# A change to a kernel

A Trainium2 kernel in Tile. Each change is traced through the code before it is run; then its result is given, and at the end why.

## The inputs

From the reference program:

~~~python
D_MODEL = 2048
BATCH = 1
SEQ = 256
DEPTH = 1
HEAD_DIM = 128
N_MIX_HEADS = D_MODEL // HEAD_DIM
A_HEADS = N_MIX_HEADS // 4
B_HEADS = (N_MIX_HEADS - A_HEADS) // 2
C_HEADS = N_MIX_HEADS - A_HEADS - B_HEADS
A_DK = HEAD_DIM
A_DV = HEAD_DIM
A_W = A_HEADS * A_DK
B_W = B_HEADS * HEAD_DIM
C_W = C_HEADS * HEAD_DIM
MIX_W = A_W + B_W + C_W
IN_SPLITS = [A_W, A_W, A_W, A_W, B_W, B_W, B_W, B_HEADS, C_W, C_W, C_W]
IN_COLS = sum(IN_SPLITS)
A_CHUNK = 64
B_Q_BLOCK = 128
C_BLOCK = 256
C_TOPK = 3
C_Q_BLOCK = 64
D_FF = 5632
CONV_W = 3
PLE_DIM = 256
EPS = 1e-6
TINY = 1e-30
NEG = -1e30
MIX_WIDTH = D_MODEL
SB_HEADS = 8
SB_HEAD_DIM = 128
SB_WIDTH = SB_HEADS * SB_HEAD_DIM
SB_BLOCK = 128
SSD_HEADS = 16
SSD_HEAD_DIM = 64
SSD_WIDTH = SSD_HEADS * SSD_HEAD_DIM
SSD_GROUPS = 2
SSD_STATE = 128
SSD_CONV = 4
SSD_CHUNK = 128
SSD_CONV_DIM = SSD_WIDTH + 2 * SSD_GROUPS * SSD_STATE
IN_PROJ_DIM = 3 * SB_WIDTH + SSD_WIDTH + SSD_CONV_DIM + SSD_HEADS
PEER_HEADS = 8
def setup_inputs(seed=0):
    out = dict(first_inputs(seed))
    for name, value in second_inputs(seed + 1).items():
        if name != "x":
            out[name + "_2"] = value
    return out
def setup_inputs(seed=0):
    import zlib
    import numpy as np
    out = dict(_drawn_inputs(seed))
    spreads = {}
    factors = {'attn_norm': 3.446,
     'fox_bf': 3.882,
     'hgrn_onorm': 7.961,
     'fox_qnorm': 8.0,
     'fox_knorm': 8.0,
     'moba_qnorm': 8.0,
     'moba_knorm': 8.0,
     'ffn_norm': 3.72,
     'conv_b': 8.0,
     'ple_norm': 64.0,
     'attn_norm_2': 3.591,
     'sb_q_norm_2': 24.406,
     'sb_k_norm_2': 21.863,
     'conv_b_2': 27.152,
     'd_skip_2': 64.0,
     'sb_out_norm_2': 50.224,
     'ssd_out_norm_2': 54.624,
     'ffn_norm_2': 64.0}
    for name, (base, spread) in spreads.items():
        noise = np.random.default_rng([zlib.crc32(name.encode()), seed]).standard_normal(out[name].shape)
        drawn = base * np.exp(spread * noise) if base else spread * noise
        out[name] = __import__('jax').numpy.asarray(drawn.astype(out[name].dtype))
    for name, factor in factors.items():
        out[name] = (out[name] * factor).astype(out[name].dtype)
    return out
~~~

## The kernel

This version passes the check below. Parts that the changes do not touch are left out, as marked.

~~~python
import math
from contextlib import ExitStack
import numpy as np
import concourse.bass as bass
import concourse.tile as tile
from concourse import mybir
from concourse._compat import with_exitstack
F32 = mybir.dt.float32
F32R = mybir.dt.float32r
U32 = mybir.dt.uint32
AF = mybir.ActivationFunctionType
ALU = mybir.AluOpType
AX = mybir.AxisListType
PSUM = bass.MemoryType.PSUM
DRAM = bass.MemoryType.DRAM
P = 128
S = 256
D = 2048
KD = D // P
HD = 128
A_H, B_H, C_H = 4, 6, 6
FF = 5632
NFG = FF // 512
PLE = 256
SB_H = 8
SSD_H = 16
SSD_P = 64
CONV2 = 1536
PK_H = 8
NKEYS = 128
TOPK = 16
NEXP = NKEYS * NKEYS
NEG_ = NEXP // 512
EPS = 1e-6
SCALE = HD ** -0.5
LN_EXP = "natural_log_exp_and_others"
BIG_NEG = -3.0e38
VECS = [
# ... lines 39 to 44 left out
VOFF = {}
# ... lines 46 to 49 left out
NVEC = _o
ROWS = [("fox_bf", 6), ("dt_bias", 16), ("a_log", 16), ("d_skip", 16), ("lb", 512)]
ROFF = {}
# ... lines 53 to 56 left out
NROW = _o
def _mm_consts():
# ... lines 59 to 70 left out
    iota = np.tile(np.arange(P, dtype=np.float32), (P, 1))
# ... lines 72 to 82 left out
C_IDENT, C_TRIU, C_GT, C_ONES, C_CMASK, C_DIST, C_SBM, C_IOTA, C_END = 0, 128, 256, 384, 512, 896, 1280, 1664, 1792
def _slabs(w, width, kc=4):
    k, n = w.shape
    a = w.reshape(k // (kc * P), kc, P, n // width, width).transpose(3, 0, 2, 1, 4)
    return np.ascontiguousarray(a).reshape(n // width, k // (kc * P), P, kc * width)
def _layout(inp):
# ... lines 89 to 122 left out
    xbc = w[:, xo: xo + CONV2]
    dt = w[:, xo + CONV2:]
    o["w_in2_x"] = _slabs(xbc[:, : 3 * 384], 384)
    o["w_in2_d"] = _slabs(np.concatenate([xbc[:, 3 * 384:], dt], 1), 400)
    cols = []
    for h in range(SB_H):
# ... lines 129 to 145 left out
    o["rows"] = np.ascontiguousarray(np.concatenate(rows))[None, :]
    o["consts"], o["hgt"], o["hgm"] = _mm_consts()
    return o
class _Job:
    def __init__(self, w, kc, n, x, start, stop, evac, pool_lo=False, before=None, pre=None):
        self.w, self.kc, self.n, self.x = w, kc, n, x
        self.start, self.stop, self.evac, self.pool_lo = start, stop, evac, pool_lo
        self.before, self.pre, self.load, self.cuts = before, pre, None, 1
        self.raw = None
@with_exitstack
def tile_kernel(ctx: ExitStack, tc: tile.TileContext, T, out, stop=None):
    nc = tc.nc
    ctx.enter_context(tc.manual_schedule())
    act, dve, pool, pe = nc.scalar, nc.vector, nc.gpsimd, nc.tensor
    cpool = ctx.enter_context(tc.tile_pool(name="cpool", bufs=1))
    wpool = ctx.enter_context(tc.tile_pool(name="wpool", bufs=1))
    mmps = ctx.enter_context(tc.tile_pool(name="mmps", bufs=4, space=PSUM))
    auxps = ctx.enter_context(tc.tile_pool(name="auxps", bufs=4, space=PSUM))
    dpool = ctx.enter_context(tc.tile_pool(name="dpool", bufs=1, space=DRAM))
    xpool = {"A": ctx.enter_context(tc.tile_pool(name="xpa", bufs=1))}
    xb = ExitStack()
    xpool["B"] = xb.enter_context(tc.tile_pool(name="xpb", bufs=1))
    act.preload_act_table_set(LN_EXP)
    uid = [0]
    def nm(s):
        uid[0] += 1
        return f"{s}_{uid[0]}"
    def aux():
        return auxps.tile([P, 512], F32, tag="aux", name=nm("aux"))
    xTin = [None] * 4
    h = cpool.tile([P, 2, D], F32, name="h")
    vecs = cpool.tile([P, NVEC], F32, name="vecs")
    cst = cpool.tile([P, C_SBM], F32, name="cst")
    rows = cpool.tile([P, NROW - 512], F32, name="rows")
    nc.sync.dma_start(vecs, T["vecs"])
    ident = cst[:, C_IDENT:C_IDENT + P]
    triu = cst[:, C_TRIU:C_TRIU + P]
    gt = cst[:, C_GT:C_GT + P]
    ones = cst[:, C_ONES:C_ONES + P]
    triu_ones = cst[:, C_TRIU:C_ONES + P]
    cmask = cst[:, C_CMASK:C_CMASK + 384]
    dist = cst[:, C_DIST:C_DIST + 384]
    def vec(name, i=0):
        off = VOFF[name][0] + i
        return vecs[:, off:off + 1]
    def row(name):
        off, w = ROFF[name]
        return rows[:, off:off + w]
    small = lambda n, tag, pool_=None: (pool_ or cpool).tile([P, n], F32, tag=tag, name=nm(tag), bufs=1 if pool_ else 2)
    active = []
    def spawn(g):
        def later():
            yield
            yield from g
        active.append(later())
    def pump():
        for g in list(active):
            try:
                next(g)
            except StopIteration:
                active.remove(g)
    def drain():
        n = 0
        while active:
            pump()
            n += 1
            assert n < 10000
    X = {}
    pk = {}
    LS = 3
    def run_jobs(jobs):
# ... lines 217 to 222 left out
        def load(upto):
            while loaded[0] <= upto and loaded[0] < len(order):
                j = order[loaded[0]]
                j.raw = wpool.tile([P, 2048], F32, tag="raw", name=nm("raw"), bufs=3)
                if j.load is not None:
                    j.load()
                for a in range(j.cuts):
                    m = j.kc * j.n // j.cuts
                    nc.sync.dma_start(j.raw[:, a * m:(a + 1) * m], j.w[:, a * m:(a + 1) * m])
                j.idx = loaded[0]
                loaded[0] += 1
        sp = {}
        def split(s):
            j, u = units[s]
            if u == 0:
                load(order.index(j) + 2)
                if j.pre is not None:
                    j.pre()
            n = 2 * j.n
            src = j.raw[:, u * n:(u + 1) * n]
            wh = wpool.tile([P, 1024], F32R, tag="wh", name=nm("wh"), bufs=4)
            wl = wpool.tile([P, 1024], F32R, tag="wl", name=nm("wl"), bufs=4)
            act.copy(wh[:, :n], src)
            on_pool = j.pool_lo and (pk.get("phase", 0) < 2 or (pk["phase"] == 2 and s % 2))
            (pool if on_pool else dve).tensor_tensor(wl[:, :n], src, wh[:, :n].bitcast(F32), op=ALU.subtract)
            sp[s] = (wh, wl)
# ... lines 249 to 251 left out
        for s, (j, u) in enumerate(units):
            if s + LS < len(units):
                split(s + LS)
            if u == 0 and j.before is not None:
                j.before()
            k = 0
            while j.x not in X:
                pump()
                k += 1
# ... lines 261 to 264 left out
            if u == 0 and j.start:
                ps = [mmps.tile([P, 512], F32, tag="mm", name=nm("mm")) for _ in range(2)]
# ... lines 267 to 280 left out
    def rstd_gen(ss, n, inv_n, tag):
# ... lines 282 to 285 left out
        yield
        act.activation(y, v, AF.Ln)
        act.activation(y, y, AF.Exp, scale=-0.5)
        yield
# ... lines 290 to 294 left out
    def xt_tiles(name, j):
        hi = xpool[name[0]].tile([P, 4, S], F32R, tag=f"{name[0]}hi{j}", name=nm(name + "hi"))
        lo = xpool[name[0]].tile([P, 4, S], F32R, tag=f"{name[0]}lo{j}", name=nm(name + "lo"))
        return hi, lo
    def split_hi(hi, src, gain=None):
        if gain is None:
            act.copy(hi, src)
        else:
            act.activation(hi, src, AF.Copy, scale=gain)
    def split_lo(lo, hi, src, gain=None):
        if gain is None:
            dve.tensor_tensor(lo, src, hi.bitcast(F32), op=ALU.subtract)
        else:
            dve.scalar_tensor_tensor(lo, src, gain, hi.bitcast(F32), op0=ALU.mult, op1=ALU.subtract)
    def split_gen(parts):
        for hi, lo, src, gain in parts:
            split_hi(hi, src, gain)
        yield
        for hi, lo, src, gain in parts:
            split_lo(lo, hi, src, gain)
    def prep_gen(name, j, gain):
# ... lines 316 to 326 left out
        yield
        yield from split_gen([(hi[:, k, :], lo[:, k, :], pss[k // 2][:, (k % 2) * S:(k % 2 + 1) * S],
                               vec(gain, 4 * j + k)) for k in range(4)])
        X[name, j] = (hi, lo)
    class Norm:
        def __init__(self, tag, parts, n):
            self.ss = cpool.tile([P, 2, parts], F32, tag="nss", name=nm("nss"), bufs=2)
            self.parts, self.n, self.tag = parts, n, tag
            self.r = None
        def part(self, t, i, src):
            junk = cpool.tile([P, 512], mybir.dt.bfloat16, tag="junk", name=nm("junk"), bufs=1)
            act.activation(junk[:, : src.shape[-1]], src, AF.Square, accum_out=self.ss[:, t, i:i + 1])
        def finish(self):
            tot = small(2, "ntot")
            dve.tensor_reduce(tot, self.ss, axis=AX.X, op=ALU.add)
            r = cpool.tile([P, 2], F32, tag="nr", name=nm("nr"), bufs=3)
            y = yield from rstd_gen(tot, 2, 1.0 / self.n, "nm")
            dve.tensor_copy(r, y)
            self.r = r
    def jobs_linear(w, n_tiles, ks, width, x, evac, order=None, **kw):
        js = []
        for n in (order or range(n_tiles)):
            cb = evac(n)
            for i, k in enumerate(ks):
                js.append(_Job(w(n, k), 4, width(n), (x, k), i == 0, i == len(ks) - 1, cb, **kw))
        return js
    def add_to_h(n, extra=None, scale=None):
        def cb(t, ps):
            hs = h[:, t, n * 512:(n + 1) * 512]
            if scale is None:
                dve.tensor_tensor(hs, ps, hs, op=ALU.add)
            else:
                k = 0
                while scale() is None:
                    pump()
                    k += 1
                    assert k < 1000
                dve.scalar_tensor_tensor(hs, ps, scale()[:, t:t + 1], hs, op0=ALU.mult, op1=ALU.add)
            if extra is not None:
                extra(t, hs)
        return cb
    def h_ready(norm, name, gain, n, parts=4):
        def f(t, hs):
            norm().part(t, n, hs)
            if t == 1:
                spawn(prep_gen(name, n, gain))
                if n == 3:
                    spawn(norm().finish())
        return f
    jobs = []
    phase = ExitStack()
    def new_phase(name, bufs=1):
        phase.close()
        return phase.enter_context(tc.tile_pool(name=name, bufs=bufs))
    mp = new_phase("mix1")
    def s2():
        return mp.tile([P, 512], F32, tag="s2", name=nm("s2"), bufs=7)
    xraw = [mp.tile([P, 1024], F32, tag=("proj", "proj", "proj", "hgZ")[j], name=nm("xraw"), bufs=(3, 3, 3, 1)[j])
            for j in range(4)]
    def first_load(j):
        return lambda: nc.sync.dma_start(xraw[j], T["xT"][j])
    def first_x(j):
        def f():
            hi, lo = xt_tiles("A1", j)
            for _ in split_gen([(hi[:, k, :], lo[:, k, :], xraw[j][:, k * S:(k + 1) * S], vec("attn_norm", 4 * j + k))
                                for k in range(4)]):
                pass
            X["A1", j] = (hi, lo)
        return f
    fox = {"turn": 0}
    hgt = mp.tile([P, 9 * P], F32R, name="hgt")
    hgm = mp.tile([P, 7 * P], F32, name="hgm")
    lb = mp.tile([P, 512], F32, name="lb")
    omlb = mp.tile([P, 512], F32, name="omlb")
    foxgq = cpool.tile([P, 3], F32, name="foxgq")
    norm1 = Norm("n1", 4, D)
    def setup_gen():
        sts = [s2()[:, :384] for _ in range(3)]
        yield
        yield
        nc.sync.dma_start(cst, T["consts"][:, :C_SBM])
        nc.sync.dma_start(rows, T["rows"][:, : NROW - 512].to_broadcast([P, NROW - 512]))
        nc.sync.dma_start(lb, T["rows"][:, NROW - 512:].to_broadcast([P, 512]))
        for i in range(3):
            nc.sync.dma_start(sts[i], T["hgt"][:, i * 384:(i + 1) * 384])
        nc.sync.dma_start(hgm, T["hgm"])
        for i, nme in enumerate(("fox_qnorm", "moba_qnorm", "sb_q_norm_2")):
            dve.tensor_scalar(foxgq[:, i:i + 1], vec(nme), SCALE, None, op0=ALU.mult)
        for _ in range(4):
            yield
        e = s2()
        r_ = s2()
        pool.tensor_tensor(e, lb, lb, op=ALU.subtract)
        for t in range(2):
            for i in range(4):
                norm1.part(t, i, h[:, t, i * 512:(i + 1) * 512])
            yield
            if t == 0:
                act.activation(e, e, AF.Exp)
                act.activation(r_, e, AF.Ln)
                act.activation(r_, r_, AF.Exp, scale=-1.0)
        pool.tensor_tensor(e, e, r_, op=ALU.mult)
        pool.tensor_tensor(lb, e, e, op=ALU.subtract)
        yield from norm1.finish()
        yield
        dve.tensor_scalar(omlb, lb, -1.0, 1.0, op0=ALU.mult, op1=ALU.add)
        for i in range(3):
            act.copy(hgt[:, i * 384:(i + 1) * 384], sts[i])
        fox["ready"] = True
    active.append(setup_gen())
    oT = [xt_tiles("B1", j) for j in range(4)]
    oT_left = [4] * 4
    def oT_done(c):
        j = c // 4
        oT_left[j] -= 1
        if not oT_left[j]:
            X["B1", j] = oT[j]
    def hgrn_gen(hd, pr):
        q3 = lambda a: a.rearrange("p (t c) -> p t c", t=2)
        while "ready" not in fox:
            yield
        e = mp.tile([P, 2, 384], F32, tag="s3", name=nm("hge"), bufs=2)
        r = mp.tile([P, 2, 384], F32, tag="s3", name=nm("hgr"), bufs=2)
        dve.tensor_scalar(e, pr[:, :, :384], -1.0, 80.0, op0=ALU.mult, op1=ALU.min)
        yield
        act.activation(e, e, AF.Exp)
        act.activation(r, e, AF.Ln, bias=1.0)
        act.activation(r, r, AF.Exp, scale=-1.0)
        yield
        kf = q3(s2())
        k, f = kf[:, :, :P], kf[:, :, P:]
        ml = omlb[:, None, hd * P:(hd + 1) * P].to_broadcast([P, 2, P])
        ll = lb[:, None, hd * P:(hd + 1) * P].to_broadcast([P, 2, P])
        pool.tensor_tensor(f, r[:, :, 256:], ml, op=ALU.mult)
        pool.tensor_tensor(f, f, ll, op=ALU.add)
        yield
        sq = mp.tile([P, 2, P], F32, tag="hgq", name=nm("hgq"), bufs=1)
        sg = mp.tile([P, 2, P], F32, tag="hgg", name=nm("hgg"), bufs=3)
        pool.tensor_tensor(k, e[:, :, 256:], r[:, :, 256:], op=ALU.mult)
        pool.tensor_tensor(k, k, ml, op=ALU.mult)
        fab = q3(s2())
        dve.tensor_scalar(fab[:, :, :P], f, 2.0 ** -60, None, op0=ALU.max)
        dve.tensor_scalar(fab[:, :, P:], f, 2.0 ** 60, 1.0, op0=ALU.mult, op1=ALU.min)
        yield
        act.activation(fab, fab, AF.Ln)
        pool.tensor_tensor(sq, pr[:, :, :P], r[:, :, :P], op=ALU.mult)
        pool.tensor_tensor(sg, pr[:, :, P:S], r[:, :, P:S], op=ALU.mult)
        yield
        g_ = q3(s2())
        g, qk = g_[:, :, :P], g_[:, :, P:]
        dve.scalar_tensor_tensor(g, fab[:, :, P:], math.log(1e-30) + 60 * math.log(2.0), fab[:, :, :P],
# ... lines 478 to 480 left out
        gh = mp.tile([P, 2, P], F32R, tag="gh", name=nm("gh"), bufs=1)
        gl = mp.tile([P, 2, P], F32R, tag="gl", name=nm("gl"), bufs=1)
        act.copy(gh, g)
        diag = small(2, "hgd")
        dve.tensor_reduce(diag, qk, axis=AX.X, op=ALU.add)
        yield
        dve.tensor_tensor(gl, g, gh.bitcast(F32), op=ALU.subtract)
        while fox["turn"] != hd:
            yield
        tp = aux()
        for t in range(2):
            pe.transpose(tp[:, t * P:(t + 1) * P], sq[:, t, :], ident)
            pe.transpose(tp[:, S + t * P:S + (t + 1) * P], k[:, t, :], ident)
        yield
        qkT = s2()
        act.copy(qkT, tp)
        def expo(t):
            pp = []
            for half in range(2):
                pt = aux()
                segs = ((0, 0, 512),) if half == 0 else ((0, 512, 512),) if t == 0 else ((0, 512, 384), (384, 1024, 128))
                for d_, o_, w_ in segs:
                    pe.matmul(pt[:, d_:d_ + w_], gh[:, t, :], hgt[:, o_:o_ + w_], start=True, stop=False)
                    pe.matmul(pt[:, d_:d_ + w_], gl[:, t, :], hgt[:, o_:o_ + w_], start=False, stop=True)
                pp.append(pt)
            return pp
        Z = mp.tile([P, 8, S], F32, tag="hgZ", name=nm("Z"), bufs=1)
        for t in range(2):
            pp = expo(t)
            yield
            for half in range(2):
                act.activation(Z[:, 4 * half:4 * half + 4, t * P:(t + 1) * P],
                               pp[half].rearrange("p (l c) -> p l c", l=4), AF.Exp)
        yield
        for lev in range(8):
# ... lines 516 to 521 left out
            if lev in (3, 7):
                yield
        at = q3(s2())
        A = [at[:, 0, :P], at[:, 0, P:]]
        cross = at[:, 1, :P]
        for t in range(2):
# ... lines 528 to 535 left out
            M = mp.tile([P, 7, P], F32, tag="hgM", name=nm("M"), bufs=1)
# ... lines 537 to 541 left out
            dve.tensor_reduce(A[t], M.rearrange("p l c -> p c l"), axis=AX.X, op=ALU.add)
        fox["turn"] += 1
        yield
        yield
# ... lines 546 to 550 left out
        yield
        oo = q3(s2())
        o, o2 = oo[:, :, :P], oo[:, :, P:]
        for t in range(2):
# ... lines 555 to 560 left out
        dve.tensor_reduce(ss, o2, axis=AX.X, op=ALU.add)
        rs = yield from rstd_gen(ss, 2, 1.0 / P, "hg")
        for t in range(2):
            dve.scalar_tensor_tensor(o2[:, t], o[:, t], rs[:, t:t + 1], sg[:, t, :], op0=ALU.mult, op1=ALU.mult)
# ... lines 565 to 568 left out
        yield
        hi, lo = oT[hd // 4]
        yield from split_gen([(hi[:, hd % 4, :], lo[:, hd % 4, :], tp[:, :S], vec("hgrn_onorm"))])
        oT_done(hd)
    slopes = np.exp2(-8.0 * np.arange(1, C_H + 1, dtype=np.float32) / np.float32(C_H)).astype(np.float32)
    def fox_prep(pr):
        z = mp.tile([P, 2, 6], F32, name="fz")
        a = mp.tile([P, 2, 6], F32, name="fa")
        lf = mp.tile([P, 2, 6], F32, name="flf")
        nlf = mp.tile([P, 2, 6], F32, name="fnlf")
        fq = mp.tile([P, 2, 6], F32, name="fq")
        dve.tensor_tensor(z, pr[:, :, 384:390], row("fox_bf")[:, None, :].to_broadcast([P, 2, 6]), op=ALU.add)
        act.activation(a, z, AF.Abs)
        act.activation(a, a, AF.Exp, scale=-1.0)
        act.activation(a, a, AF.Ln, bias=1.0)
        dve.scalar_tensor_tensor(lf, z, 0.0, a, op0=ALU.min, op1=ALU.subtract)
        dve.tensor_scalar(nlf, lf, -1.0, None, op0=ALU.mult)
# ... lines 586 to 616 left out
    def attn_gen(c, pr, kind, hd):
        isf = kind == "fox"
        gq = foxgq[:, 0:1] if isf else foxgq[:, 1:2]
        qkT = yield from qk_gen(pr, s2, gq, vec(kind + "_knorm"))
        while isf and "fq" not in fox:
            yield
        lg = aux()
        pe.matmul(lg[:, 0:P], qkT[:, 0:P], qkT[:, S:S + P], start=True, stop=not isf)
        if isf:
            nlf = fox["nlf"]
            n0 = nlf[:, 0, hd:hd + 1].to_broadcast([P, P])
            n1 = nlf[:, 1, hd:hd + 1].to_broadcast([P, P])
            pe.matmul(lg[:, 0:P], n0, triu, start=False, stop=True)
        pe.matmul(lg[:, P:384], qkT[:, P:S], qkT[:, S:], start=True, stop=not isf)
        if isf:
            pe.matmul(lg[:, P:S], n0, triu, start=False, stop=False)
# ... lines 633 to 635 left out
        L = s2()
        rng = ((0, P), (P, 384))
        if isf:
            for t, (a, b) in enumerate(rng):
                dve.scalar_tensor_tensor(L[:, a:b], lg[:, a:b], fox["fq"][:, t, hd:hd + 1], cmask[:, a:b],
                                         op0=ALU.add, op1=ALU.add)
        else:
            dve.scalar_tensor_tensor(L[:, :384], dist, -float(slopes[hd]), lg[:, :384], op0=ALU.mult, op1=ALU.add)
        nmx = small(2, "atm")
        for t, (a, b) in enumerate(rng):
            dve.tensor_reduce(nmx[:, t:t + 1], L[:, a:b], axis=AX.X, op=ALU.max, negate=True)
        yield
        sm = small(2, "ats")
        for t, (a, b) in enumerate(rng):
            act.activation(L[:, a:b], L[:, a:b], AF.Exp, bias=nmx[:, t:t + 1], accum_out=sm[:, t:t + 1])
        yield
        rsm = small(2, "atr")
        dve.reciprocal(rsm, sm)
        for t, (a, b) in enumerate(rng):
            dve.tensor_scalar(L[:, a:b], L[:, a:b], rsm[:, t:t + 1], None, op0=ALU.mult)
        yield
# ... lines 657 to 660 left out
        yield
        wT = s2()
        act.copy(wT[:, :384], tp[:, :384])
        yield
# ... lines 665 to 669 left out
        hi, lo = oT[c // 4]
        yield from split_gen([(hi[:, c % 4, :], lo[:, c % 4, :], po[:, :S], None)])
        oT_done(c)
    def w_in_evac(width, spawner):
        box = {}
        def out_of(t, ps):
            act.activation(box["p"][:, t, :width], ps[:, :width], AF.Copy, scale=norm1.r[:, t:t + 1])
        def late():
            while norm1.r is None:
                yield
            for t in range(2):
                out_of(t, box[t])
            spawner(box["p"])
        def cb(t, ps):
            if t == 0:
                box["p"] = mp.tile([P, 2, 512], F32, tag="proj", name=nm("proj"), bufs=3)
            if norm1.r is None:
                box[t] = ps
                if t == 1:
                    spawn(late())
                return
            out_of(t, ps)
            if t == 1:
                spawner(box["p"])
        return cb
    def sp_hg(n):
        return w_in_evac(512, lambda pr: spawn(hgrn_gen(n, pr)))
    def sp_f0(n):
        def f(pr):
            spawn(fox_prep(pr))
            spawn(attn_gen(4, pr, "fox", 0))
        return w_in_evac(390, f)
    def sp_c(n):
        if n < 5:
            return w_in_evac(384, lambda pr: spawn(attn_gen(5 + n, pr, "fox", n + 1)))
        return w_in_evac(384, lambda pr: spawn(attn_gen(5 + n, pr, "moba", n - 5)))
    jobs = []
    jobs += jobs_linear(lambda n, k: T["w_in_a"][n, k], 4, range(4), lambda n: 512, "A1", sp_hg)
    for j in range(4):
        jobs[j].pre, jobs[j].load = first_x(j), first_load(j)
    for t in range(2):
        jobs[4 + t].load = lambda t=t: nc.sync.dma_start(h[:, t], T["x"][:, t])
    jobs[0].cuts = 2
    jobs += jobs_linear(lambda n, k: T["w_in_b"][n, k], 1, range(4), lambda n: 390, "A1", sp_f0)
    jobs += jobs_linear(lambda n, k: T["w_in_c"][n, k], 11, range(4), lambda n: 384, "A1", sp_c)
    wo = lambda n, k: T["w_out"][n, k]
    norm2 = []
    def get2():
        if not norm2:
            norm2.append(Norm("n2", 4, D))
        return norm2[0]
    jobs += jobs_linear(wo, 4, range(3), lambda n: 512, "B1", lambda n: add_to_h(n))
    jobs += jobs_linear(wo, 4, [3], lambda n: 512, "B1",
                        lambda n: add_to_h(n, h_ready(get2, "A2", "ffn_norm", n)))
    if stop == "mix1":
        run_jobs(jobs)
        drain()
        nc.sync.dma_start(out, h)
        phase.close()
        xb.close()
        return
    fb = {}
    def open_ffn():
        fb["pool"] = new_phase("ffn")
        act.preload_act_table_set("gelu_apprx_tanh") if False else None
    ACTT = {}
    def ffn_gen(g, pg, pu):
        fp = fb["pool"]
        hi = fp.tile([P, 4, S], F32R, tag="fhi", name=nm("fhi"), bufs=3)
        lo = fp.tile([P, 4, S], F32R, tag="flo", name=nm("flo"), bufs=3)
        for q in range(2):
# ... lines 741 to 747 left out
            a = fp.tile([P, 2, S], F32, tag="fa", name=nm("fa"), bufs=2)
            for kk in range(2):
                cc = 4 * g + 2 * q + kk
                z = tg[:, kk * S:(kk + 1) * S]
                act.activation(a[:, kk, :], z, AF.Identity, scale=vec("conv_w2", cc), bias=vec("conv_b", cc))
            yield
            for kk in range(2):
# ... lines 755 to 763 left out
            b = fp.tile([P, 2, S], F32, tag="fb", name=nm("fb"), bufs=2)
            dve.tensor_tensor(b.rearrange("p k s -> p (k s)"), a.rearrange("p k s -> p (k s)"), tu, op=ALU.mult)
            yield
            yield from split_gen([(hi[:, 2 * q:2 * q + 2, :], lo[:, 2 * q:2 * q + 2, :], b, None)])
        X["F", g] = (hi, lo)
    def ffn_evac(g, which):
        def cb(t, ps):
            if t == 0:
                fb[g, which] = fb["pool"].tile([P, 2, 512], F32, tag="f" + which, name=nm("f" + which), bufs=2)
            act.activation(fb[g, which][:, t, :], ps, AF.Copy, scale=get2().r[:, t:t + 1])
            if t == 1 and which == "u":
                spawn(ffn_gen(g, fb.pop((g, "g")), fb.pop((g, "u"))))
        return cb
    def ffn_down(g):
        last = g == NFG - 1
        js = []
        for n in range(4):
            cb = add_to_h(n, h_ready(get3, "B2", "ple_norm", n)) if last else add_to_h(n)
            js.append(_Job(T["w_down"][n, g], 4, 512, ("F", g), True, True, cb))
        return js
    norm3 = []
    def get3():
        if not norm3:
            norm3.append(Norm("n3", 4, D))
        return norm3[0]
    first = len(jobs)
    for g in range(NFG):
        for which, w in (("g", "w_gate"), ("u", "w_up")):
            for k in range(4):
                jobs.append(_Job(T[w][g, k], 4, 512, ("A2", k), k == 0, k == 3, ffn_evac(g, which)))
        if g > 1:
            jobs += ffn_down(g - 2)
    jobs += ffn_down(NFG - 2) + ffn_down(NFG - 1)
    jobs[first].before = open_ffn
    if stop == "ffn":
        run_jobs(jobs)
        drain()
        nc.sync.dma_start(out, h)
        phase.close()
        xb.close()
        return
    def open_ple():
        fb["pool"] = new_phase("ple")
        pp = fb["pool"]
        pt = pp.tile([P, 2, S], F32, name="pTr")
        act.dma_start(pt, T["pT"])
        hi = pp.tile([P, 2, S], F32R, name="phi")
        lo = pp.tile([P, 2, S], F32R, name="plo")
        act.copy(hi, pt)
        dve.tensor_tensor(lo, pt, hi.bitcast(F32), op=ALU.subtract)
        X["p", 0] = (hi, lo)
    norm4 = []
    def get4():
        if not norm4:
            norm4.append(Norm("n4", 4, D))
        return norm4[0]
    def ple_gate(n):
        def cb(t, ps):
            if t == 0:
                fb["sig"] = fb["pool"].tile([P, 2, 512], F32, tag="sig", name=nm("sig"), bufs=2)
            act.activation(fb["sig"][:, t, :], ps, AF.Sigmoid, scale=get3().r[:, t:t + 1])
        return cb
    def ple_proj(n, name="A3", gain="attn_norm_2"):
        ready = h_ready(get4, name, gain, n)
        def cb(t, ps):
            sg = fb["sig"][:, t, :]
            dve.tensor_tensor(sg, sg, ps, op=ALU.mult)
            hs = h[:, t, n * 512:(n + 1) * 512]
            pool.tensor_tensor(hs, hs, sg, op=ALU.add)
            ready(t, hs)
        return cb
    first = len(jobs)
    for n in range(4):
        for k in range(4):
            jobs.append(_Job(T["w_ple_gate"][n, k], 4, 512, ("B2", k), k == 0, k == 3, ple_gate(n)))
        jobs.append(_Job(T["w_ple_proj"][n, 0], 2, 512, ("p", 0), True, True, ple_proj(n)))
    jobs[first].before = open_ple
    if stop == "block1":
        run_jobs(jobs)
        drain()
        nc.sync.dma_start(out, h)
        phase.close()
        xb.close()
        return
    m2 = {}
    def open_mix2():
        mp = fb["pool"] = new_phase("mix2")
        act.preload_act_table_set(LN_EXP)
        m2["sbm"] = mp.tile([P, 384], F32, name="sbm")
        act.dma_start(m2["sbm"], T["consts"][:, C_SBM:C_IOTA])
        m2["xs"] = mp.tile([P, 2, 1024], F32, name="xs")
        m2["y"] = mp.tile([P, 2, 1024], F32, name="y")
        m2["bc"] = mp.tile([P, 4, S], F32, name="bc")
        m2["btok"] = mp.tile([P, 2, P], F32, name="btok")
        m2["cbm"] = mp.tile([P, 4, P], F32, name="cbm")
        m2["ass"] = mp.tile([P, 2, SB_H], F32, name="ass")
        m2["dt"] = mp.tile([P, 2, SSD_H], F32, name="dt")
        m2["adt"] = mp.tile([P, 2, SSD_H], F32, name="adt")
        m2["sd"] = mp.tile([P, 2 * SSD_H], F32, name="sd")
        m2["left"] = 5
        m2["bT"] = [xt_tiles("B3", j) for j in range(4)]
        m2["aleft"] = [4, 4]
    def t2():
        return fb["pool"].tile([P, 512], F32, tag="t2", name=nm("t2"), bufs=6)
    def u3():
        return fb["pool"].tile([P, 768], F32, tag="u3", name=nm("u3"), bufs=4)
    def sb_gen(hd, pr):
        qkT = yield from qk_gen(pr, t2, foxgq[:, 2:3], vec("sb_k_norm_2"))
        lg = aux()
        pe.matmul(lg[:, :S], qkT[:, S:S + P], qkT[:, :S], start=True, stop=True)
# ... lines 874 to 877 left out
        act.activation(L, lg[:, :384], AF.Abs)
        act.activation(L, L, AF.Exp, scale=-1.0)
        act.activation(L, L, AF.Ln, bias=1.0)
        yield
        dve.scalar_tensor_tensor(nk, lg[:, :384], 0.0, L, op0=ALU.max, op1=ALU.add)
# ... lines 883 to 894 left out
        yield
        act.activation(lbt, lbt, AF.Exp)
        yield
        pool.tensor_tensor(lbt, lbt, m2["sbm"], op=ALU.mult)
# ... lines 899 to 914 left out
        yield
        dve.tensor_reduce(m2["ass"][:, :, hd], o2.rearrange("p (t c) -> p t c", t=2), axis=AX.X, op=ALU.add)
        hi, lo = m2["bT"][hd // 4]
        yield from split_gen([(hi[:, hd % 4, :], lo[:, hd % 4, :], tp[:, :S], vec("sb_out_norm_2", hd))])
        m2["aleft"][hd // 4] -= 1
        if not m2["aleft"][hd // 4]:
            X["B3", hd // 4] = m2["bT"][hd // 4]
        if m2["aleft"] == [0, 0]:
            tot = small(2, "atot")
            dve.tensor_reduce(tot, m2["ass"], axis=AX.X, op=ALU.add)
            y = yield from rstd_gen(tot, 2, 1.0 / 1024, "ar")
            m2["ar"] = cpool.tile([P, 2], F32, name="arr")
            dve.tensor_copy(m2["ar"], y)
# ... lines 928 to 953 left out
        act.activation(e, e, AF.Ln, bias=1.0)
        act.activation(e, e, AF.Exp, scale=-1.0)
# ... lines 956 to 993 left out
        act.activation(u, a, AF.Exp, scale=-1.0)
# ... lines 995 to 1014 left out
    def ssd_gen():
# ... lines 1016 to 1057 left out
        for t in range(2):
            for q in range(4):
# ... lines 1060 to 1068 left out
                E = t2()
                act.activation(E, pt, AF.Exp)
                e3 = E.rearrange("p (i c) -> p i c", i=4)
                dve.tensor_tensor(e3, e3, cbm[:, 2 * t + q // 2, None, :].to_broadcast([P, 4, P]), op=ALU.mult)
                yield
                pt = aux()
                for i in range(4):
                    hd = 4 * q + i
                    pe.matmul(pt[:, i * SSD_P:(i + 1) * SSD_P], E[:, i * P:(i + 1) * P],
                              xs[:, t, hd * SSD_P:(hd + 1) * SSD_P], start=True, stop=True)
                yield
                ys = y[:, t, q * 256:(q + 1) * 256]
                dve.tensor_tensor(ys, pt[:, :256], ys, op=ALU.add)
        m2["ydone"] = True
    def z_gen(n, zs):
        ss = small(2, "zss")
        while "ydone" not in m2:
            yield
        for t in range(2):
            e = t2()
            dve.tensor_scalar(e, zs[t], -1.0, 80.0, op0=ALU.mult, op1=ALU.min)
            yield
            act.activation(e, e, AF.Exp)
            act.activation(e, e, AF.Ln, bias=1.0)
            act.activation(e, e, AF.Exp, scale=-1.0)
            yield
            pool.tensor_tensor(e, e, zs[t], op=ALU.mult)
# ... lines 1096 to 1110 left out
        hi, lo = m2["bT"][2 + n]
        yield from split_gen([(hi[:, k, :], lo[:, k, :], pss[k // 2][:, (k % 2) * S:(k % 2 + 1) * S],
                               vec("ssd_out_norm_2", 4 * n + k)) for k in range(4)])
        X["B3", 2 + n] = (hi, lo)
        yr = yield from rstd_gen(ss, 2, 1.0 / 512, "zr")
        r = cpool.tile([P, 2], F32, tag="yr", name=nm("yr"), bufs=2)
        dve.tensor_copy(r, yr)
        m2["yr", n] = r
    def m2_evac(width, spawner):
        box = {}
        def cb(t, ps):
            if t == 0:
                box["p"] = fb["pool"].tile([P, 2, 400], F32, tag="proj2", name=nm("proj2"), bufs=3)
            act.activation(box["p"][:, t, :width], ps[:, :width], AF.Copy, scale=get4().r[:, t:t + 1])
            if t == 1:
                spawner(box["p"])
        return cb
    def z_evac(n):
        box = []
        def cb(t, ps):
            z = u3()[:, :512]
            act.activation(z, ps, AF.Copy, scale=get4().r[:, t:t + 1])
            box.append(z)
            if t == 1:
                spawn(z_gen(n, list(box)))
        return cb
    def sp_d(n):
        def f(pr):
            spawn(conv_gen(3, pr))
            spawn(dt_gen(pr))
            spawn(ssd_gen())
        return m2_evac(400, f)
    norm5 = []
    def get5():
        if not norm5:
            norm5.append(Norm("n5", 4, D))
        return norm5[0]
# ... lines 1148 to 1151 left out
    jobs += jobs_linear(lambda n, k: T["w_in2_s"][n, k], 8, range(4), lambda n: 384, "A3",
                        lambda n: m2_evac(384, lambda pr: spawn(sb_gen(n, pr))))
    jobs += jobs_linear(lambda n, k: T["w_in2_z"][n, k], 2, range(4), lambda n: 512, "A3", z_evac)
    jobs[first].before = open_mix2
    wo2 = lambda n, k: T["w_out2"][n, k]
    jobs += jobs_linear(wo2, 4, [0, 1], lambda n: 512, "B3", lambda n: add_to_h(n, None, lambda: m2.get("ar")))
    jobs += jobs_linear(wo2, 4, [2], lambda n: 512, "B3", lambda n: add_to_h(n, None, lambda: m2.get(("yr", 0))))
    jobs += jobs_linear(wo2, 4, [3], lambda n: 512, "B3",
                        lambda n: add_to_h(n, h_ready(get5, "A4", "ffn_norm_2", n), lambda: m2.get(("yr", 1))))
    if stop == "mix2":
        run_jobs(jobs)
        drain()
        nc.sync.dma_start(out, h)
        phase.close()
        xb.close()
        return
    R = 12
    sub = ExitStack()
    def open_peer():
        phase.close()
        xb.close()
        mp = fb["pool"] = phase.enter_context(tc.tile_pool(name="peer", bufs=1))
        pre = pk["pre"] = sub.enter_context(tc.tile_pool(name="pre", bufs=1))
        one = lambda n, shape, dt=F32: pre.tile(shape, dt, name=n)
        pk["iota"] = one("iota", [P, P])
        act.dma_start(pk["iota"], T["consts"][:, C_IOTA:C_END])
        pk["tv"] = one("tv", [P, 2, 16, TOPK])
        pk["ti"] = one("ti", [P, 2, 16, TOPK], U32)
        pk["tif"] = one("tif", [P, 2, 16, TOPK])
        pk["bs"] = one("bs", [P, 2, PK_H, TOPK])
        pk["bp"] = one("bp", [P, 2, PK_H, TOPK], U32)
        for n in ("i1", "i2", "ga"):
            pk[n] = one(n, [P, 2, P])
        pk["st1"] = ExitStack()
        pool1 = pk["p1"] = pk["st1"].enter_context(tc.tile_pool(name="pre1", bufs=1))
        pk["G"] = dpool.tile([S, NEXP], F32, name="G")
        pk["qleft"] = 4
    def query_gen(n, qsb):
        p1 = pk["p1"]
        qT = p1.tile([P, 4, S], F32, tag="qT", name=nm("qT"), bufs=1)
        skT = p1.tile([P, 512], F32, tag="skT", name=nm("skT"), bufs=2)
# ... lines 1193 to 1202 left out
        sc = p1.tile([P, 2, 512], F32, tag="sc", name=nm("sc"), bufs=2)
# ... lines 1204 to 1212 left out
        def top16(v, i, src):
            dve.max(v[:, 0:8], src)
            dve.max_index(i[:, 0:8], v[:, 0:8], src)
            dve.match_replace(src, v[:, 0:8], src, BIG_NEG)
            dve.max(v[:, 8:16], src)
            dve.max_index(i[:, 8:16], v[:, 8:16], src)
        for t in range(2):
# ... lines 1220 to 1223 left out
            for hh in range(2):
                c = 4 * n + 2 * hh
                cand = p1.tile([P, TOPK, TOPK], F32, tag="cand", name=nm("cand"), bufs=2)
                dve.tensor_tensor(cand, tv[:, t, c, :, None].to_broadcast([P, TOPK, TOPK]),
                                  tv[:, t, c + 1, None, :].to_broadcast([P, TOPK, TOPK]), op=ALU.add)
                hd = 2 * n + hh
                top16(pk["bs"][:, t, hd, :], pk["bp"][:, t, hd, :], cand.rearrange("p a b -> p (a b)"))
                yield
        pk["qleft"] -= 1
        if pk["qleft"] == 0:
            spawn(gate_gen())
    def gate_gen():
# ... lines 1236 to 1238 left out
        for t in range(2):
# ... lines 1240 to 1242 left out
            yield
            act.activation(ga, ga, AF.Exp)
            yield
            sm = p1.tile([P, PK_H], F32, tag="gsm", name=nm("gsm"), bufs=1)
# ... lines 1247 to 1249 left out
            for w, (dst, op, imm) in enumerate((("i1", ALU.logical_shift_right, 4), ("i2", ALU.bitwise_and, 15))):
                pu = p1.tile([P, P], U32, tag="gpu", name=nm("gpu"), bufs=2)
                pf = p1.tile([P, P], F32, tag="gpf", name=nm("gpf"), bufs=2)
                dve.tensor_single_scalar(pu, pk["bp"][:, t].rearrange("p h k -> p (h k)"), imm, op=op)
                dve.tensor_copy(pf, pu)
                for q in range(2):
                    eq = p1.tile([P, 64, TOPK], F32, tag="geq", name=nm("geq"), bufs=1)
# ... lines 1257 to 1264 left out
        with ExitStack() as es:
            p2 = es.enter_context(tc.tile_pool(name="pre2", bufs=1))
            iota = pk["iota"]
            i1T, i2T, gaT = (p2.tile([P, S], F32, name=n) for n in ("i1T", "i2T", "gaT"))
# ... lines 1269 to 1280 left out
            def contract(a, oh):
                nonlocal stage
                if a % 16 == 0:
                    stage = p2.tile([P, 16, P], F32, tag="gst", name=nm("gst"), bufs=2)
                pt = aux()
                for i in range(4):
                    pe.matmul(pt[:, i * P:(i + 1) * P], oh[:, 1, i, :], oh[:, 0, i, :], start=True, stop=True)
                return a, pt, stage
            def store(a, pt, stage):
                act.copy(stage[:, a % 16:a % 16 + 4, :], pt.rearrange("p (a c) -> p a c", a=4))
                if a % 16 == 12:
                    act.dma_start(pk["G"][a - 12:a + 4, :].rearrange("t (i j) -> i t j", j=P), stage)
            pend = []
            for a in range(0, S + 8, 4):
                if a < S:
                    oh = p2.tile([P, 2, 4, P], F32, tag="oh", name=nm("oh"), bufs=3)
# ... lines 1297 to 1313 left out
    def up_gen(g):
        while "done" not in pk:
            yield
        if "post" not in pk:
            pk["post"] = sub.enter_context(tc.tile_pool(name="post", bufs=1))
        pp = pk["post"]
        gt_ = pp.tile([P, 2, 512], F32, tag="gt", name=nm("gt"), bufs=3)
# ... lines 1321 to 1329 left out
        hi = pp.tile([P, 4, S], F32R, tag="uhi", name=nm("uhi"), bufs=3)
        lo = pp.tile([P, 4, S], F32R, tag="ulo", name=nm("ulo"), bufs=3)
# ... lines 1332 to 1341 left out
    def q_evac(n):
        box = {}
        def cb(t, ps):
            if t == 0:
                box["q"] = pk["p1"].tile([P, 2, 512], F32, tag="qsb", name=nm("qsb"), bufs=2)
            act.activation(box["q"][:, t, :], ps, AF.Copy, scale=get5().r[:, t:t + 1])
            if t == 1:
                spawn(query_gen(n, box["q"]))
        return cb
    def down_evac(g):
        def cb(t, ps):
            if t == 0:
                pk["ring", g] = fb["pool"].tile([P, 2, 512], F32, tag="ring", name=nm("ring"), bufs=R)
            act.activation(pk["ring", g][:, t, :], ps, AF.Gelu, scale=get5().r[:, t:t + 1])
        return cb
    def up_out(n):
        def cb(t, hs):
            nc.sync.dma_start(out[t * P:(t + 1) * P, n * 512:(n + 1) * 512], hs)
        return cb
    first = len(jobs)
    jobs += jobs_linear(lambda n, k: T["w_q"][n, k], 4, range(4), lambda n: 512, "A4", q_evac, pool_lo=True)
    jobs[first].before = open_peer
    def down_jobs(g, pool_lo=False):
        return [_Job(T["w_pd"][g, k], 4, 512, ("A4", k), k == 0, k == 3, down_evac(g), pool_lo) for k in range(4)]
# ... lines 1366 to 1373 left out
        def start_next(g=g):
            if g + 2 < NEG_:
                spawn(up_gen(g + 2))
# ... lines 1377 to 1384 left out
_INS = [
# ... lines 1386 to 1391 left out
def kernel(**inputs):
# ... lines 1393 to 1395 left out
    arrays, T = {}, {}
    for name, a in _layout({k: inputs[k] for k in _INS}).items():
        arrays[f"in_{name}_dram"] = a
        T[name] = nc.dram_tensor(f"in_{name}_dram", a.shape, mybir.dt.from_np(a.dtype), kind="ExternalInput").ap()
    out = nc.dram_tensor("out_0_dram", (S, D), F32, kind="ExternalOutput").ap()
# ... lines 1401 to 1405 left out
~~~

## The check

Each version is built for the chip and then run in the instruction-level simulator with its race detector on. The run must end, and the outputs must be finite and agree with the reference within bounds. A version can fail by a data race, a semaphore race, a deadlock, NaN or inf, wrong values, a read of memory that it has not written, or a refusal by the build. The simulator fills memory that was never written with NaN and refuses most reads of bytes that still belong to an earlier tile. Tile gives a tile its slot at its first write; tiles of one tag take their slots in the order in which the code first writes them, while other ready work may be reordered; a deadlock over slots is found when the kernel is built.

## Change 1, to the kernel above

~~~diff
--- before.py
+++ after.py
@@ -153,7 +153,7 @@
         self.before, self.pre, self.load, self.cuts = before, pre, None, 1
         self.raw = None
 @with_exitstack
-def tile_kernel(ctx: ExitStack, tc: tile.TileContext, T, out, stop=None):
+def tile_kernel(ctx: ExitStack, tc: tile.TileContext, T, out):
     nc = tc.nc
     ctx.enter_context(tc.manual_schedule())
     act, dve, pool, pe = nc.scalar, nc.vector, nc.gpsimd, nc.tensor
@@ -192,6 +192,11 @@
         off, w = ROFF[name]
         return rows[:, off:off + w]
     small = lambda n, tag, pool_=None: (pool_ or cpool).tile([P, n], F32, tag=tag, name=nm(tag), bufs=1 if pool_ else 2)
+    warm = cpool.tile([P, 512], mybir.dt.bfloat16, tag="junk", name="warm")
+    pool.memset(warm, 0.0)
+    wps = aux()
+    for i in range(14):
+        pe.matmul(wps, warm[:, :P], warm, start=i == 0, stop=i == 13)
     active = []
     def spawn(g):
         def later():
@@ -393,41 +398,45 @@
                 pass
             X["A1", j] = (hi, lo)
         return f
-    fox = {"turn": 0}
+    fox = {"turn": 0, "begun": 0}
     hgt = mp.tile([P, 9 * P], F32R, name="hgt")
     hgm = mp.tile([P, 7 * P], F32, name="hgm")
     lb = mp.tile([P, 512], F32, name="lb")
     omlb = mp.tile([P, 512], F32, name="omlb")
     foxgq = cpool.tile([P, 3], F32, name="foxgq")
     norm1 = Norm("n1", 4, D)
-    def setup_gen():
-        sts = [s2()[:, :384] for _ in range(3)]
-        yield
-        yield
-        nc.sync.dma_start(cst, T["consts"][:, :C_SBM])
+    sts = [s2()[:, :384] for _ in range(3)]
+    def load_consts():
+        nc.sync.dma_start(cst[:, :C_CMASK], T["consts"][:, :C_CMASK])
         nc.sync.dma_start(rows, T["rows"][:, : NROW - 512].to_broadcast([P, NROW - 512]))
         nc.sync.dma_start(lb, T["rows"][:, NROW - 512:].to_broadcast([P, 512]))
         for i in range(3):
             nc.sync.dma_start(sts[i], T["hgt"][:, i * 384:(i + 1) * 384])
+    def load_masks():
         nc.sync.dma_start(hgm, T["hgm"])
+        nc.sync.dma_start(cst[:, C_CMASK:], T["consts"][:, C_CMASK:C_SBM])
+    def setup_gen():
+        for _ in range(5):
+            yield
+        for t in range(2):
+            for i in range(4):
+                norm1.part(t, i, h[:, t, i * 512:(i + 1) * 512])
+            yield
+        yield from norm1.finish()
         for i, nme in enumerate(("fox_qnorm", "moba_qnorm", "sb_q_norm_2")):
             dve.tensor_scalar(foxgq[:, i:i + 1], vec(nme), SCALE, None, op0=ALU.mult)
-        for _ in range(4):
+        for _ in range(0):
             yield
         e = s2()
         r_ = s2()
         pool.tensor_tensor(e, lb, lb, op=ALU.subtract)
-        for t in range(2):
-            for i in range(4):
-                norm1.part(t, i, h[:, t, i * 512:(i + 1) * 512])
-            yield
-            if t == 0:
-                act.activation(e, e, AF.Exp)
-                act.activation(r_, e, AF.Ln)
-                act.activation(r_, r_, AF.Exp, scale=-1.0)
+        yield
+        act.activation(e, e, AF.Exp)
+        act.activation(r_, e, AF.Ln)
+        act.activation(r_, r_, AF.Exp, scale=-1.0)
+        yield
         pool.tensor_tensor(e, e, r_, op=ALU.mult)
         pool.tensor_tensor(lb, e, e, op=ALU.subtract)
-        yield from norm1.finish()
         yield
         dve.tensor_scalar(omlb, lb, -1.0, 1.0, op0=ALU.mult, op1=ALU.add)
         for i in range(3):
@@ -443,7 +452,7 @@
             X["B1", j] = oT[j]
     def hgrn_gen(hd, pr):
         q3 = lambda a: a.rearrange("p (t c) -> p t c", t=2)
-        while "ready" not in fox:
+        while "ready" not in fox or fox["begun"] != hd:
             yield
         e = mp.tile([P, 2, 384], F32, tag="s3", name=nm("hge"), bufs=2)
         r = mp.tile([P, 2, 384], F32, tag="s3", name=nm("hgr"), bufs=2)
@@ -491,6 +500,7 @@
         for t in range(2):
             pe.transpose(tp[:, t * P:(t + 1) * P], sq[:, t, :], ident)
             pe.transpose(tp[:, S + t * P:S + (t + 1) * P], k[:, t, :], ident)
+        fox["begun"] += 1
         yield
         qkT = s2()
         act.copy(qkT, tp)
@@ -707,8 +717,9 @@
     jobs += jobs_linear(lambda n, k: T["w_in_a"][n, k], 4, range(4), lambda n: 512, "A1", sp_hg)
     for j in range(4):
         jobs[j].pre, jobs[j].load = first_x(j), first_load(j)
-    for t in range(2):
-        jobs[4 + t].load = lambda t=t: nc.sync.dma_start(h[:, t], T["x"][:, t])
+    for i, f in enumerate((lambda: nc.sync.dma_start(h[:, 0], T["x"][:, 0]),
+                           lambda: nc.sync.dma_start(h[:, 1], T["x"][:, 1]), load_consts, load_masks)):
+        jobs[(4, 5, 7, 8)[i]].load = f
     jobs[0].cuts = 2
     jobs += jobs_linear(lambda n, k: T["w_in_b"][n, k], 1, range(4), lambda n: 390, "A1", sp_f0)
     jobs += jobs_linear(lambda n, k: T["w_in_c"][n, k], 11, range(4), lambda n: 384, "A1", sp_c)
@@ -721,13 +732,6 @@
     jobs += jobs_linear(wo, 4, range(3), lambda n: 512, "B1", lambda n: add_to_h(n))
     jobs += jobs_linear(wo, 4, [3], lambda n: 512, "B1",
                         lambda n: add_to_h(n, h_ready(get2, "A2", "ffn_norm", n)))
-    if stop == "mix1":
-        run_jobs(jobs)
-        drain()
-        nc.sync.dma_start(out, h)
-        phase.close()
-        xb.close()
-        return
     fb = {}
     def open_ffn():
         fb["pool"] = new_phase("ffn")
@@ -795,13 +799,6 @@
             jobs += ffn_down(g - 2)
     jobs += ffn_down(NFG - 2) + ffn_down(NFG - 1)
     jobs[first].before = open_ffn
-    if stop == "ffn":
-        run_jobs(jobs)
-        drain()
-        nc.sync.dma_start(out, h)
-        phase.close()
-        xb.close()
-        return
     def open_ple():
         fb["pool"] = new_phase("ple")
         pp = fb["pool"]
@@ -838,13 +835,6 @@
             jobs.append(_Job(T["w_ple_gate"][n, k], 4, 512, ("B2", k), k == 0, k == 3, ple_gate(n)))
         jobs.append(_Job(T["w_ple_proj"][n, 0], 2, 512, ("p", 0), True, True, ple_proj(n)))
     jobs[first].before = open_ple
-    if stop == "block1":
-        run_jobs(jobs)
-        drain()
-        nc.sync.dma_start(out, h)
-        phase.close()
-        xb.close()
-        return
     m2 = {}
     def open_mix2():
         mp = fb["pool"] = new_phase("mix2")
@@ -1158,13 +1148,6 @@
     jobs += jobs_linear(wo2, 4, [2], lambda n: 512, "B3", lambda n: add_to_h(n, None, lambda: m2.get(("yr", 0))))
     jobs += jobs_linear(wo2, 4, [3], lambda n: 512, "B3",
                         lambda n: add_to_h(n, h_ready(get5, "A4", "ffn_norm_2", n), lambda: m2.get(("yr", 1))))
-    if stop == "mix2":
-        run_jobs(jobs)
-        drain()
-        nc.sync.dma_start(out, h)
-        phase.close()
-        xb.close()
-        return
     R = 12
     sub = ExitStack()
     def open_peer():
~~~

### Trace

1. Hunks in order.
 - `tile_kernel` loses the parameter `stop`.
 - `warm` (cpool, tag "junk", bf16 [128,512]) is memset by Pool. Fourteen matmuls write `wps`, an `aux` PSUM tile.
 - `fox` gains "begun".
 - `sts` (three "s2" tiles) is allocated outside the generator. The constant DMAs move to `load_consts` and `load_masks`, and `cst` is loaded in two pieces.
 - `setup_gen` is reordered: five yields, norm parts, `finish`, `foxgq`, then `e`, `r_`, `lb`, `omlb`, `hgt`.
 - `hgrn_gen` waits for `fox["begun"] == hd` and increments it after the transposes.
 - Jobs 4, 5, 7 and 8 get `load` callbacks.
 - Four `if stop == ...` blocks go.

2. Removed blocks. Each ran only for a named `stop`; the default was None, so none ran in the passing kernel and no wait goes with them. A remaining `stop` would be a NameError; every printed use is removed. The call in `kernel` is left out, so whether it passes `stop` is unseen.

3. Warm-up legality. `pool.memset(warm, 0.0)` writes SBUF, which GpSimd may do. `pe.matmul(wps, warm[:, :P], warm, ...)` has a 128×128 stationary operand and a 512-column moving operand. The fp32 output is 512×4 = 2048 bytes, exactly one bank, within the Trainium skill's rule of one bank per matmul. `start=i == 0` opens the group, so stale PSUM bits do not matter, and `stop=i == 13` closes it. Both operands are the same tile, which TensorE only reads. `warm` is fully written before it is read, and the Pool-to-PE dependency is through a tile. No new operand is illegal.

4. Does `warm` clash with "junk"? Norm's tile is `cpool.tile([P, 512], bfloat16, tag="junk", bufs=1)`, the same size, and cpool has `bufs=1`, so no bytes are added. The first `norm1.part` write waits until the fourteen matmuls are done; those wait only on the memset. There is no cycle. `wps` has no reader, so its release depends on PE accesses alone, and the next owner of that `aux` slot comes after it. `aux` and `nm` are defined above the new lines. This closes on the ring of four with one dead tile.

5. When do the loads run? `split(s)` calls `load(order.index(j) + 2)` at `u == 0`, and the main loop calls `split(s + LS)` with LS = 3. A job with kc = 4 has two units of `n = 2 * j.n` columns.
 - Job 4 loads at split of unit 4, s = 1 (`h[:, 0]`).
 - Job 5 loads at unit 6, s = 3 (`h[:, 1]`).
 - Job 7 loads at unit 10, s = 7 (`load_consts`).
 - Job 8 loads at unit 12, s = 9 (`load_masks`).

 The first splits and the pump call lie in left-out lines.

6. Can `setup_gen` read `h` or `lb` before their DMAs are issued? With one pump per unit, pump p falls at s = p − 1. Pumps 1 to 5 yield. Pump 6 (s = 5) runs the parts for t = 0, and pump 7 (s = 6) those for t = 1; `h` was issued at s = 1 and 3. Pump 8 starts `finish`, whose `rstd_gen` prints two yields, so it ends at pump 10 (s = 9). There `pool.tensor_tensor(e, lb, lb, ...)` reads `lb`, issued at s = 7. That gives a margin of two units.

7. The pump rate is the weak point: at two pumps per unit, pump 10 would be s = 4, before s = 7, and `lb` would be unwritten. Test against the passing code: there `finish` ran over pumps 9 to 11. At two per unit, `norm1.r` would exist by s = 5, before the first evacuation at s = 7, and `late()` in `w_in_evac` would be dead. At one per unit `r` appears about s = 10 and `late()` is needed. The extra `while j.x not in X: pump()` does not fire early, since `first_x` sets `X["A1", j]` inside split. The printed design fits one pump per unit, though the line is unseen.

8. Other constants. `ident`, `triu`, `gt` and `ones` lie in columns 0 to 511, written by `cst[:, :C_CMASK]` in `load_consts`. `cmask` and `dist` are columns 512 to 1279, written by `load_masks`. The two pieces cover the whole C_SBM = 1280. The first reader of `ident` is `hgrn_gen`, after "ready" at about pump 13. `hgm` would serve the left-out `M` lines, about pump 26, after s = 9. `rows` is first used in `fox_prep`, after job 19. `foxgq` reads `vecs`, loaded at the top, and is read in `attn_gen`, far later.

9. "s2" order. `sts` is written at s = 7, `e` and `r_` at pump 10 or after: five of seven slots. Every other "s2" writer in `hgrn_gen` is behind `"ready" not in fox`, and attention is later. `act.copy(hgt[...], sts[i])` frees `sts` just before "ready". The `sts` DMAs meet a fresh ring, so the sync queue does not stall there.

10. `late()` and PSUM. `mmps` has four slots. n = 0 holds two from s = 0 until `late()` at about pump 10; n = 1 takes two at s = 8; n = 2 first needs a slot at s = 16. Both earlier pairs are drained by then.

11. Does "begun" deadlock? hd = 0 passes at begun = 0; its transposes need `turn == 0`, then begun becomes 1. hd = 1 enters, waits for `turn == 1`, which hd 0 sets with no dependence on hd 1, then sets begun = 2. The same holds up to hd = 3. All increments are Python state, and each head waits only for counts that earlier heads raise with no dependence on later ones, so no cycle exists among the generators.

12. Slots under the delay. "proj" has three buffers. hd 0 starts at pump 13, transposes at about 20, turn at about 28. hd 1 starts near 20, transposes near 28, turn near 36. hd 2 turns near 44, hd 3 near 52. Proj tile 4 (job 19, s = 39) needs hd 1's `pr` free, whose likely last reader is just after turn, near s = 38. Tile 5 (s = 47) needs hd 2's, near s = 46; tile 6 (s = 55) needs hd 3's, near s = 54. Each fits by about one unit, with the final readers in left-out lines. "hgZ" has one slot and is used strictly by turn. The "s2" ring carries fewer simultaneous early tiles, because only one `hgrn_gen` may be between start and transposes.

13. Numeric effect. The arithmetic on `lb`, `omlb` and `norm1.r` is the same set of operations. `Square` parts still precede `finish`, and `r` is set before `late()` uses it. The warm matmuls feed nothing.

14. Weighing. No certain fault appears. The riskiest new access is `pool.tensor_tensor(e, lb, lb, ...)` against the moved `lb` DMA, closed by job 7's load at s = 7 against pump 10 at one pump per unit. Next comes a slot cycle on "proj" or "s2" from the later hgrn heads, which has a small margin by count. The forecast is that the version passes, with the unseen pump line and slot timing as the remaining doubt.

Verdict before the run: it passes the check (chance of passing: 77 in 100).

### Result

The version passed the check.

## Why change 1 passed

A near version deadlocked:

~~~text
DeadlockException: Deadlock detected!
Tile raw_114_585 (needed by I-586, InstDMACopy from kernel.py::231) is waiting for a slot of tag 'raw' of pool 'wpool' (bufs=3); all of that tag's slots are held by raw_104_535, raw_87_444, raw_92_483.
Tile hgr_103_533 (needed by I-557, InstActivation from kernel.py::458) is waiting for a slot of tag 's3' of pool 'mix1' (bufs=2); all of that tag's slots are held by hge_102_532, hgr_97_509.
If the tiles on a line above must be live at the same time, raise bufs= for their tag or give some of them another tag.
  line 1405, in kernel: with tile.TileContext(nc) as tc:
~~~

From that version to this one (the hunks that bear on the fault; 8 others are left out):

~~~diff
--- before.py
+++ after.py
@@ -394,5 +399,5 @@
             X["A1", j] = (hi, lo)
         return f
-    fox = {"turn": 0}
+    fox = {"turn": 0, "begun": 0}
     hgt = mp.tile([P, 9 * P], F32R, name="hgt")
     hgm = mp.tile([P, 7 * P], F32, name="hgm")
@@ -449,5 +453,5 @@
     def hgrn_gen(hd, pr):
         q3 = lambda a: a.rearrange("p (t c) -> p t c", t=2)
-        while "ready" not in fox:
+        while "ready" not in fox or fox["begun"] != hd:
             yield
         e = mp.tile([P, 2, 384], F32, tag="s3", name=nm("hge"), bufs=2)
@@ -497,4 +501,5 @@
             pe.transpose(tp[:, t * P:(t + 1) * P], sq[:, t, :], ident)
             pe.transpose(tp[:, S + t * P:S + (t + 1) * P], k[:, t, :], ident)
+        fox["begun"] += 1
         yield
         qkT = s2()
~~~

The change could most easily have broken on the two-slot "s3" ring that holds each head's `e` and `r` in `hgrn_gen`. The near version gated a head only with `while "ready" not in fox`, so a second head could begin while the previous one was still in its early stages. Its message shows this: the slots are held by `hge_102_532` and `hgr_97_509`, and `hgr_103_533` waits at I-557, an activation. The last printed readers of an earlier `r` are the two Pool multiplies that write `sq` and `sg`. The passing loop adds `fox["begun"] != hd`, and `fox["begun"] += 1` stands after those multiplies and after the transposes that read `sq`. So every printed reader of one head's `r`, and of its tile in the single "hgq" slot, is in the code before the next head's first write. By the stated slot rule, slots are given at first write in code order, so on these two rings no request of a later head now precedes the release it needs.

The `raw` line is likely a consequence: `raw` is released only after `act.copy(wh[:, :n], src)` and the subtract that reads its `wh`, and that copy is on the same engine as I-557. The message does not show the hop that closes the cycle back to `hgr_97_509`. That "begun" alone cures it is not run; the early setup lines differ too.

On a chip. No chip run of this version is shown, and a pass in the simulator leaves that open.

The trace in hindsight. Step 12 came closest: "only one `hgrn_gen` may be between start and transposes" is the protection, but it was applied to "s2" and never to "s3" or "hgq". Step 14 put the main risk on the `lb` read instead. Step 12 is false in saying "hgZ" is "used strictly by turn": the first tile of that tag is `xraw[3]`, which `first_x(3)` reads before any head. Step 11 tested only Python state, not slots. Steps 6 to 8, 10 and 12 rested on a guessed pump rate in left-out `run_jobs` lines; step 2 left the call in `kernel` unseen. The pass settles in the simulator the doubts about `lb`, "proj" and `late()`.

To carry over. When a change lets several generators of one kind start by a shared flag, check each small ring they share: the last reader of one instance's tile should stand in the code before the next instance's first write to that slot.
